# A change to a kernel

A Trainium2 kernel in raw Bass. Each change is traced through the code before it is run; then its result is given, and at the end why.

## The inputs

From the reference program:

~~~python
D_MODEL = 2048
BATCH = 1
SEQ = 256
DEPTH = 1
HEAD_DIM = 128
N_MIX_HEADS = D_MODEL // HEAD_DIM
A_HEADS = N_MIX_HEADS // 4
B_HEADS = (N_MIX_HEADS - A_HEADS) // 2
C_HEADS = N_MIX_HEADS - A_HEADS - B_HEADS
A_DK = HEAD_DIM
A_DV = HEAD_DIM
A_W = A_HEADS * A_DK
B_W = B_HEADS * HEAD_DIM
C_W = C_HEADS * HEAD_DIM
MIX_W = A_W + B_W + C_W
IN_SPLITS = [A_W, A_W, A_W, A_W, B_W, B_W, B_W, B_HEADS, C_W, C_W, C_W]
IN_COLS = sum(IN_SPLITS)
A_CHUNK = 64
B_Q_BLOCK = 128
C_BLOCK = 256
C_TOPK = 3
C_Q_BLOCK = 64
D_FF = 5632
CONV_W = 3
PLE_DIM = 256
EPS = 1e-6
TINY = 1e-30
NEG = -1e30
MIX_WIDTH = D_MODEL
BLOCK = 128
SWA_HEADS = 16
SWA_KV_HEADS = 2
SWA_HEAD_DIM = 64
SWA_GROUP = SWA_HEADS // SWA_KV_HEADS
WINDOW = 128
REL_BUCKETS = 32
REL_MAX_DIST = 128
MLA_HEADS = 8
MLA_Q_RANK = 384
MLA_KV_RANK = 128
MLA_NOPE_DIM = 128
MLA_ROPE_DIM = 64
MLA_V_DIM = 128
MLA_QK_DIM = MLA_NOPE_DIM + MLA_ROPE_DIM
ROPE_THETA = 10000.0
D_FF_2 = 4 * D_MODEL
OFF_SWA_Q = 0
def setup_inputs(seed=0):
    out = dict(first_inputs(seed))
    for name, value in second_inputs(seed + 1).items():
        if name != "x":
            out[name + "_2"] = value
    return out
def setup_inputs(seed=0):
    import zlib
    import numpy as np
    out = dict(_drawn_inputs(seed))
    spreads = {}
    factors = {'attn_norm': 3.946,
     'fox_bf': 4.395,
     'hgrn_onorm': 8.0,
     'fox_qnorm': 8.0,
     'fox_knorm': 8.0,
     'moba_qnorm': 8.0,
     'moba_knorm': 8.0,
     'ffn_norm': 4.233,
     'conv_b': 8.0,
     'ple_norm': 64.0,
     'b_mod_2': 5.096,
     'attn_norm_g_2': 8.0,
     'swa_sinks_2': 200.0,
     'rel_bias_2': 12.301,
     'mla_q_norm_g_2': 31.587,
     'mla_kv_norm_g_2': 38.469,
     'mlp_norm_g_2': 22.836,
     'final_norm_g_2': 21.845}
    for name, (base, spread) in spreads.items():
        noise = np.random.default_rng([zlib.crc32(name.encode()), seed]).standard_normal(out[name].shape)
        drawn = base * np.exp(spread * noise) if base else spread * noise
        out[name] = __import__('jax').numpy.asarray(drawn.astype(out[name].dtype))
    for name, factor in factors.items():
        out[name] = (out[name] * factor).astype(out[name].dtype)
    return out
~~~

## The kernel

This version passes the check below. Parts that the changes do not touch are left out, as marked.

~~~python
from contextlib import ExitStack
import numpy as np
import concourse.bass as bass
from concourse import mybir
F32 = mybir.dt.float32
F32R = mybir.dt.float32r
ACT = mybir.ActivationFunctionType
ALU = mybir.AluOpType
AX = mybir.AxisListType
P = 128
T = 256
DM = 2048
# ... lines 13 to 40 left out
RAW = 4
# ... lines 42 to 53 left out
def stages(*names):
    return {n: i + 1 for i, n in enumerate(names)}
class Counts:
    def __init__(self, eng, **start):
        self.eng, self.n, self.i, self.per = eng, dict(start), None, {}
    def val(self, name, value):
        step = self.per.get(name, 0)
        return value + self.i * step if step else value
    def loop(self, times, body, **per):
        before = dict(self.n)
        with self.eng.Fori(0, times) as i:
            self.i, self.per = i, per
            body()
        up = {k: self.n[k] - before[k] for k in self.n}
        assert all(up[k] == per.get(k, 0) for k in up), (up, per)
        self.i, self.per = None, {}
# ... lines 70 to 77 left out
HA = timed((H_EXP, "exp_nf"), (H_EXP, "lb_exp"), (H_LN, "ln"), (H_SIGQ, "sig_q"),
           *[(H_LV + H_STEP * n + 1, f"exp{m}") for n, m in enumerate(LVL + [128])], (H_GATE, "sig_g"),
           (H_END, "at01"), (H_END + 1, "sq"), (H_END + 2, "rms"))
HV = timed((H_EXP, "lb_d"), (H_LNIN, "ln_in"), (H_SCAN, "w_free_q"), (H_SILUQ, "silu_q"),
           *[(H_LV + H_STEP * n + d, f"{w}{m}") for n, m in enumerate(LVL + [128]) for d, w in ((0, "dec"), (1, "kq"))],
           (H_GATE + 1, "silu_g"), (H_END + 2, "rstd"), (H_END + 4, "done"))
HP = timed(*[(H_LV + H_STEP * n, f"lvl{m}") for n, m in enumerate([0] + LVL + [128])],
           (H_END + 1, "o"), (H_END + 2, "var"), (H_END + 4, "rstd"))
def build(nc, a):
    ctx = ExitStack()
    with ctx:
# ... lines 89 to 91 left out
        def sem(name):
            return ctx.enter_context(nc.semaphore(name))
        raw = at("raw", [P, RAW, 2048], 0)
# ... lines 95 to 104 left out
        tk_a = at("tk_a", [P, 3, T], 140)
        xm = at("xm", [P, KB // 2, 2, T], 144, F32R)
        cum = at("cum", [P, A_H, T], 132)
        gsig = at("gsig", [P, A_H, T], 128)
        sec = at("sec", [P, 37, T], 144)
        xd = at("xd", [P, KB, 2, T + 2], 148, F32R)
        sec2 = at("sec2", [P, U_IN2 + 1, T], 96)
        lat = at("lat", [P, 28, T], 148)
        vlat = at("vlat", [P, 2, MLA_H * HD], 168)
        xlat = at("xlat", [P, 4, 2, T], 136, F32R)
        S0, S1 = 0, 19
        ident = at("ident", [P, P], 181)
        ones = at("ones", [P, P], 181.5)
        dist = at("dist", [P, T], 182)
        causal = at("causal", [P, T], 183)
        par = at("par", [P, NPAR], 184)
        mod = at("mod", [P, 6 * KB], 185.75)
        modp = at("modp", [P, NMOD], 186.25)
        gmod = at("gmod", [P, 2 * KB], 187)
        small = at("small", [P, 64], 187.125)
        stat = lambda J, n: small[:, 8 * (J % 3) + 2 * n:8 * (J % 3) + 2 * n + 2]
        fqt = small[:, 24:24 + 2 * B_H]
        gsc = at("gsc", [P, 2], 187.375)
        T0 = 187.5
        sq = at("sq", [P, 2, 4, T], T0)
        rstd = at("rstd", [P, T + 2], T0 + 9)
        yn = at("yn", [P, 4, T], T0 + 10.25)
        tb = at("tb", [P, 2, T + 2], T0 + 14.5)
        tk = at("tk", [P, 2, T], T0 + 10)
        pin = at("pin", [P, 2, T], T0 + 12)
        crow = at("crow", [KB, P], T0 + 14)
        cexp = at("cexp", [KB, P], T0 + 14.5)
        sqs = at("sqs", [P, 4, T], T0 + 15)
        kk = at("kk", [P, A_H, T], T0)
        kq = at("kq", [P, A_H, T], T0 + 4)
        atd = at("atd", [P, 2, 512], T0 + 8)
        at01 = at("at01", [P, 512], T0 + 12)
        vtok = at("vtok", [P, 2, 512], T0 + 14)
        hmask = at("hmask", [P, 8, P], 128 + 8)
        prob = at("prob", [P, 3, 3 * P], T0)
        probT = at("probT", [P, 2, 3 * P], T0 + 4.5)
        vt = at("vt", [P, 2 * P], T0 + 9)
        vfox = at("vfox", [P, 2, B_H * HD], 144 + 2 * B_H)
        vmoba = at("vmoba", [P, 2, C_H * HD], 144 + 19 + 2 * C_H)
        rtok = small[:, 40:42]
        gtmp = at("gtmp", [B_H, T], T0 + 17)
        fsum = at("fsum", [B_H, T], T0 + 17)
        fkey = at("fkey", [P, T], T0 + 18, F32R)
        hsq = at("hsq", [P, 2, 512], T0)
        hsql = at("hsql", [P, 2, 512], T0 + 6, F32R)
        hsqh = at("hsqh", [P, 2, 512], T0 + 10, F32R)
        hrs = at("hrs", [P, T], T0 + 4)
        hpair = at("hpair", [P, T], T0 + 5, F32R)
        strip = at("strip", [P, 2 * B_H - 1 + P], T0 + 19, F32R)
        apair = at("apair", [P, T], T0 + 1, F32R)
        pick = at("pick", [P, 2 * B_H], T0 + 19.625, F32R)
        hsq4 = at("hsq4", [P, 4, T], 136)
        hvr = at("hvr", [P, 2, T], 142)
        cossin = at("cossin", [P, 2, T], T0 + 17)
        perm = at("perm", [P, 2 * P + MLA_R // 2], T0 + 19)
        rtmp = at("rtmp", [P, 2, T], 98)
        relb = at("relb", [REL + 1, SWA_H], 180.5)
        oneh = at("oneh", [REL + 1, 384], T0 + 12)
        rrow = at("rrow", [SWA_H, 384], T0 + 13.5)
        acc = [[at("acc00", [P, 1024], T0), at("acc01", [P, 1024], T0 + 4)],
               [at("acc10", [P, 1024], T0 + 14), at("acc11", [P, 1024], 176.25)]]
        up = at("up", [P, 2, T], 144)
        yf = at("yf", [P, 2, T], 146)
        hs = at("hs", [P, CH, 2, T], 148, F32R)
        hs2 = [at("hs2a", [P, CH, 2, T], 128, F32R), at("hs2b", [P, CH, 2, T], 64, F32R)]
        y = at("y", [P, KB, T], 96)
        ytok = at("ytok", [P, 2, KB // 2 * P], 128)
        rcol = small[:, 24:26]
        rstd_b = at("rstd_b", [P, T + 2], 146)
        px = at("px", [P, 2, 2, T], 148 + 2 * CH_LAST, F32R)
        hg = at("hg", [P, 2, T + 2], 164)
        cv = at("cv", [P, 2, T], 166.25)
        gel = at("gel", [P, CH, T], 168.25)
        tap_col = lambda n, j, i: par[:, COLS["conv"][0] + 4 * (CH * n + j) + i:COLS["conv"][0] + 4 * (CH * n + j) + i + 1]
        PS = [ctx.enter_context(nc.psum_tensor(f"ps{i}", [P, 512], F32)) for i in range(8)]
# ... lines 185 to 190 stand in the diff
        s_dch = sem("dve_chain")
        s_par, s_p, s_c, s_hm, s_cs, s_cact = map(sem, (
            "params_loaded", "p_loaded", "c_loaded", "hmask_loaded", "cossin_loaded", "c_exp_ready"))
        s_crow, s_cw, s_cb = map(sem, ("c_silu_ready", "c_silu_written", "c_spread"))
        s_x = [sem(f"x_loaded{g}") for g in range(4)]
        s_w0, s_const = sem("first_half_loaded"), sem("constants_loaded")
        s_hc, s_scl, s_tap = sem("low_half_copied"), sem("block_scaled"), sem("last_tap_ready")
        s_ones = sem("ones_ready")
        s_sqr = sem("squares_merged")
        s_w2 = sem("third_half_loaded")
        s_pick, s_fT, s_fq = sem("selectors_ready"), sem("gate_sums_transposed"), sem("gate_sums_by_query")
        s_sh = sem("shift_split")
        s_ch, s_cl = sem("latent_hi_ready"), sem("latent_pair_ready")
        s_sq, s_sqh, s_sqs, s_ssq, s_rms, s_yn, s_yh, s_xs = map(sem, (
            "squares_ready", "squares_halved", "squares_added", "square_sums", "rms_ready", "normed",
            "x_hi_ready", "x_pair_ready"))
        s_ha, s_hv, s_hp = map(sem, ("hgrn_act", "hgrn_dve", "hgrn_pe"))
        s_hsq, s_hss, s_hrms, s_hr, s_hb, s_hn, s_qk = map(sem, (
            "head_squares", "head_square_sums", "head_rms", "head_rstd", "head_rstd_spread",
            "head_normed", "qk_ready"))
        s_hlow = sem("head_squares_low")
        s_accT, s_accx = sem("sums_transposed"), sem("sums_added")
        s_rspread, s_rtok = sem("root_as_columns"), sem("root_by_token_ready")
        s_vT, s_vt, s_fa, s_fv = map(sem, ("v_transposed", "v_tokens", "gate_act", "gate_dve"))
        s_sc, s_lg, s_nm, s_ex, s_pr, s_tr, s_pt, s_pv, s_oe = map(sem, (
            "scores_ready", "scores_taken", "neg_max_ready", "exp_ready", "probs_ready",
            "probs_transposed", "probsT_copied", "pv_ready", "out_taken"))
        s_rl, s_rp, s_rr, s_rw, s_rb = map(sem, (
            "rel_loaded", "rel_rows_psum", "rel_rows_sbuf", "rel_rows_written", "bias_loaded"))
        s_pm, s_kvr = map(sem, ("rope_swapped", "rope_done"))
        s_conv, s_gel, s_hy, s_hh, s_h = map(sem, ("conv_ready", "gelu_ready", "h_ready", "h_hi_ready", "h_pair_ready"))
        s_ps, s_pled = map(sem, ("ple_sigmoid", "ple_added"))
        s_lsq, s_rcol, s_rrow, s_yx = map(sem, ("last_squares", "root_by_token", "root_spread", "x_weighted"))
        s_fin, s_out = map(sem, ("final_ready", "out_stored"))
        s_yT, s_ftok = map(sem, ("first_half_transposed", "first_half_by_token_ready"))
        block = ctx.enter_context(nc.Block())
        cols = lambda name: par[:, COLS[name][0]:COLS[name][0] + COLS[name][1]]
        col = lambda name, k=0: par[:, COLS[name][0] + k:COLS[name][0] + k + 1]
        SH1, SC1, G1, SH2, SC2, G2 = (mod[:, KB * i:KB * (i + 1)] for i in range(6))
        GAIN = {**{n: cols(n) for n in ("attn", "ffn", "ple")}, "attn2": gmod[:, 0:KB], "mlp2": gmod[:, KB:2 * KB]}
        FIRST = {}
        u0 = b0 = 0
        for name, nu, nb in (("A", U_A, 14), ("B", U_B, 16), ("C", U_C, 15), ("out", U_OUT, 16), ("outb", U_OUT, 16),
                             ("ffn1", U_FFN1 - KB // 4, 2 * (D_FF // P) + CH * NC1), ("plep", U_PLEP, 8),
                             ("down1", KB // 4, KB), ("pleg", U_PLEG, 16),
                             ("in2", U_IN2, U_IN2), ("uq", U_UQ, 6), ("ukv", U_UKV, 8),
                             ("out2", U_OUT, 16), ("out2b", U_OUT, 16), ("ffn2", U_FFN2, NC2 * (CH + KB))):
            FIRST[name] = (u0, b0)
            u0 += nu
            b0 += nb
        FIRST["end"] = (u0, b0)
        FREE_AT_END = [(b0 - 4 + n) % 4 for n in range(3)] + [7]
        assert u0 == UNITS
        J_FOX, J_MOBA, J_SWA, J_MLA = 0, B_H, B_H + C_H, B_H + C_H + SWA_H
        J_END = J_MLA + MLA_H
        N_ATTN, N_FFN, N_PLE, N_ATTN2, N_MLP2, N_FINAL = range(6)
        XS = {}
        n = 0
        for name, k in (("attn", 16), ("mix", 16), ("ffn", 16), ("p", 2), ("ple", 16), ("attn2", 16),
                        ("mix2", 16), ("mlp2", 16), ("mlp2n", 16)):
            XS[name] = n
            n += k
        RSTD = {n: rstd_a if n == N_ATTN else rstd_b if n == N_ATTN2 else rstd for n in range(6)}
        def gemm_blocks(kind, h):
            if kind == "full":
                return [(0, [(t, 8 * h + t) for t in range(8)], h == 0, h == 1)]
            if kind == "eight":
                return [(h, [(t, t) for t in range(8)], True, True)]
            if kind == "quad":
                return [(2 * h + b, [(4 * b + k, k) for k in range(4)], True, True) for b in range(2)]
            raise ValueError(kind)
        NBLK = {"full": 1, "eight": 2, "quad": 4}
        XPAIR = [xs[:, k, :, :] for k in range(KB)]
        XFFN = XPAIR[0:8] + [xc[:, k, :, :] for k in range(8)]
        XP = [px[:, k, :, :] for k in range(2)]
        XD = [xd[:, k, :, :] for k in range(KB)]
        XOF = {"attn": XPAIR, "ffn": XFFN, "ple": XPAIR, "attn2": XD, "mlp2": XD}
        SPLIT_COLS = {U_A + U_B - 1: (32, 64), FIRST["in2"][0] + U_IN2 - 1: (64, P)}
        XLAT = [xlat[:, k, :, :] for k in range(4)]
        XMIX = {"out": [xm[:, k, :, :] for k in range(KB // 2)] + XPAIR[8:16], "out2": XPAIR[8:16] + XPAIR[0:8]}
# ... lines 271 to 277 left out
        FIRST_BLOCKS, ENTRY_SUMS = 4, {5: (0, 1), 6: (2,), 7: (3,)}
        MOD_UNIT = 5
        JOB_LAG = 3
        LEVELS = LVL + [128]
        FOX_V, FOX_J, MOBA_N = 8, 13, 2 * U_C - 9
        MIX_AT = 29
        HN_BANK = (4, 5, 7, 6)
        MOBA_J = 1
        REL_AT, VT_AT, LAT, SWA_EARLY = 24, 8, 21, 8
        MLA_J = 2
        SQ_EIGHT, SQ_QUAD, SQ_PLE = 5, 3, 10
        SUMS = lambda n: n + 3 if n else 0
        summed_to = lambda n, i=0: sqs[:, n % 2, :] if n else sqs[:, i, :]
        MERGES = lambda n: 3 * (n - 1) if n else 0
        def share(n, i, first, end):
            i, m = i - first, end - first
            return range(n * i // m, n * (i + 1) // m) if 0 <= i < m else ()
        normed_in = lambda u: share(KB, u, 3, 14)
        LATE_MODS = 18
        POOL_MODS = NMOD - LATE_MODS
        fox_steps = lambda i: share(B_H + JOB_LAG, i, FOX_J, MOBA_N)
        moba_steps = lambda i: share(C_H + JOB_LAG, i, MOBA_J, 2 * U_OUT - 1)
        SWA_STEP = [9, 10, 12, 13, 15, 16, 18, 19, 24, 25, 27, 28, 30, 31, 33, 34, 35, 36, 37]
        swa_steps = lambda i: [s for s, at_half in enumerate(SWA_STEP) if at_half == i]
        mla_steps = lambda i: share(MLA_H + JOB_LAG, i, MLA_J, 2 * U_OUT - 1)
        out_taken = lambda steps, i: [j - JOB_LAG for j in steps(i) if j >= JOB_LAG]
        qt = lambda t: slice(t * P, (t + 1) * P)
        into = lambda j: strip[:, 2 * B_H - 1 - j:2 * B_H - 1 - j + P]
        spread = lambda j: pick[:, j:j + 1].to_broadcast([P, P])
        low_rows = lambda n: slice(32, 32 + n)
        acc_cols = lambda t, first, n: acc[t][first // 1024][:, first % 1024:first % 1024 + n]
        part = lambda t: slice(P * t, P * (2 * t + 1))
        keys = lambda t: P * (t + 1)
        TOK = {}
        for first, n, tile in ((8, A_H, vtok), (U_A + 2 * B_H, B_H, vfox), (U_A + U_B + 2 * C_H, C_H, vmoba)):
            for k in range(4):
                TOK[first + k] = (tile, 0, 512, k, 4)
            for k in range(n - 4):
                TOK[first + 4 + k] = (tile, 512, T, k, 2)
        TOK_BANKS = {512: 2, T: 1}
        assert all(n in (4, 6) for n in (A_H, B_H, C_H))
        def fox_job(h):
            return dict(scores=lambda t: [(sec[:, S0 + h, qt(t)], sec[:, S0 + B_H + h, 0:keys(t)]),
                                          (spread(h), fkey[:, 0:keys(t)])],
                        bias=causal, scale=1.0, slope=None, sink=None, row=lambda t: fqt[:, B_H * t + h:B_H * t + h + 1],
                        v=[vfox[:, q, h * P:(h + 1) * P] for q in range(2)], rows=slice(0, P), out=mix[:, A_H + h, :])
        def moba_job(h):
            return dict(scores=lambda t: [(sec[:, S1 + h, qt(t)], sec[:, S1 + C_H + h, 0:keys(t)])],
                        bias=dist, scale=None, slope=SLOPES[h], sink=None,
                        v=[vmoba[:, q, h * P:(h + 1) * P] for q in range(2)], rows=slice(0, P), out=mix[:, A_H + B_H + h, :])
        SWA_V, SWA_K, SWA_Q, CQ, CKV, KR = 0, (1, U_IN2), (2, 3, 4, 5, 10, 11, 12, 13), 6, 9, 14
        KR_HALF, KEY_ROWS = (KR, U_IN2), (slice(0, MLA_R), slice(MLA_R, P))
        QN, QR, KN, VN = 0, 8, 12, 20
        LATENT_BANKS = [2 if key else 1 for key in KEY_HALVES]
        FIRST_KEY = KEY_HALVES.index(1)
        _dst = [iter([lat[:, o + q:o + q + 2, :].rearrange("p a t -> p (a t)") for o, n in parts for q in range(0, n, 2)])
                for parts in (((QR, 4), (QN, 8)), ((VN, 8), (KN, 8)))]
        assert 168 == 148 + VN
        LATENT_DST = [[next(_dst[key]) for _ in range(1 + key)] for key in KEY_HALVES]
        VALUE_HALF = {n: g for g, n in enumerate([n for n, key in enumerate(KEY_HALVES) if key][0:2])}
        for n, g in VALUE_HALF.items():
            LATENT_DST[n] = [vlat[:, t, 512 * g:512 * (g + 1)] for t in range(2)]
        ROPE = [sec2[:, KR, :]] + [lat[:, QR + q, :] for q in range(4)]
        ROPE_AT = 5
        def swa_job(h):
            r = slice(SWA_D * (h % 2), SWA_D * (h % 2) + SWA_D)
            assert SWA_KV == 2 and 2 * SWA_D == P
            return dict(scores=lambda t: [(sec2[:, SWA_Q[h // 2], qt(t)], sec2[:, SWA_K[h % 2], 0:keys(t)])],
                        bias=tbias[:, h, ::-1], scale=SWA_D ** -0.5, slope=None, sink=col("sink", h),
                        v=[vt[:, qt(q)] for q in range(2)], rows=r, out=mix[r, h // 2, :])
        def mla_job(h):
            return dict(scores=lambda t: [(lat[:, QN + h, qt(t)], lat[:, KN + h, 0:keys(t)]),
                                          (lat[:, QR + h // 2, qt(t)], sec2[:, KR_HALF[h % 2], 0:keys(t)])],
                        bias=causal, scale=(MLA_N + MLA_R) ** -0.5, slope=None, sink=None,
                        v=[vlat[:, q, h * P:(h + 1) * P] for q in range(2)], rows=slice(0, P), out=mix[:, 8 + h, :])
        @block.sync
        def _(sp):
            def load_x(g):
                sp.dma_start(x[:, 4 * g:4 * g + 4, :], a["x"][:, 4 * g:4 * g + 4, :]).then_inc(s_x[g], 16)
            sp.dma_start(par[:, :], a["par"]).then_inc(s_par, 16)
            load_x(0)
            sp.dma_start(raw[:, 0, 0:1024], a["w"][0, :, 0:1024]).then_inc(s_w0, 16)
            load_x(1)
            sp.dma_start(raw[:, 0, 1024:2048], a["w"][0, :, 1024:2048]).then_inc(s_raw[0], 16)
            sp.dma_start(raw[:, 1, 0:1024], a["w"][1, :, 0:1024]).then_inc(s_w2, 16)
            sp.dma_start(raw[:, 1, 1024:2048], a["w"][1, :, 1024:2048]).then_inc(s_raw[1], 16)
            load_x(2)
            load_x(3)
            for u in range(2, RAW):
                sp.dma_start(raw[:, u, :], a["w"][u, :, :]).then_inc(s_raw[u], 16)
            for dst, src in ((ident[:, :], a["ident"]), (dist[:, :], a["dist"]), (causal[:, :], a["causal"])):
                sp.dma_start(dst, src).then_inc(s_const, 16)
            sp.dma_start(hmask[:, :, :], a["hmask"]).then_inc(s_hm, 16)
# ... lines 371 to 384 stand in the diff
                             ytok[:, q, :].rearrange("p (a t) -> p a t", t=T)).then_inc(s_out, 16)
                for k, n in ((8, 4),) if q == 0 else ((12, 2), (14, 2)):
                    sp.wait_ge(s_fin, (k + n) // 2 - 4)
                    sp.dma_start(a["out"][:, k:k + n, :], y[:, k:k + n, :]).then_inc(s_out, 16)
            sp.wait_ge(s_out, 80)
        @block.gpsimd
        def _(pool):
            pool.dma_start(crow[:, :], a["c"]).then_inc(s_c, 16)
            pool.wait_ge(s_raw[1], 16)
            for n in range(MOD_SLOTS):
                pool.dma_start(modraw[:, n, :], a["wmod"][n, :, :]).then_inc(s_modl[n], 16)
            pool.wait_ge(s_crow, 1)
            pool.dma_start(c_dram, crow[:, :]).then_inc(s_cw, 16)
            pool.wait_ge(s_cw, 16)
            pool.dma_start(cb[:, :], bass.AP(tensor=c_dram.tensor, offset=0, ap=[[0, P], [1, KB * P]])).then_inc(s_cb, 16)
            with pool.Fori(0, POOL_MODS // MOD_SLOTS - 1) as i:
                for n in range(MOD_SLOTS):
                    pool.wait_ge(s_modu, i * MOD_SLOTS + n + 1)
                    pool.dma_start(modraw[:, n:n + 1, :],
                                   a["wmod"][bass.ds(i * MOD_SLOTS + (MOD_SLOTS + n), 1), :, :]
                                   .rearrange("a p n -> p a n")).then_inc(s_modl[n], 16)
            def mod_loads(m0, m1):
                for m in range(m0, m1):
                    pool.wait_ge(s_modu, m - MOD_SLOTS + 1)
                    pool.dma_start(modraw[:, m % MOD_SLOTS, :], a["wmod"][m, :, :]).then_inc(s_modl[m % MOD_SLOTS], 16)
            pool.wait_ge(s_xs, XS["p"] + 2)
            pool.dma_start(relb[:, :], a["rel"]).then_inc(s_rl, 16)
            pool.dma_start(oneh[:, :], a["oneh"]).then_inc(s_rl, 16)
            mod_loads(POOL_MODS, POOL_MODS + MOD_SLOTS)
            pool.wait_ge(s_rr, 1)
            pool.dma_start(rel_dram, rrow[:, :]).then_inc(s_rw, 16)
            pool.wait_ge(s_rw, 16)
            pool.wait_ge(s_used, 2 * FIRST["in2"][0])
            for g in range(4):
                src = bass.AP(tensor=rel_dram.tensor, offset=g * 4 * 384, ap=[[1, P], [384, 4], [1, T]])
                pool.dma_start(tbias[:, 4 * g:4 * g + 4, :], src).then_inc(s_rb, 16)
            mod_loads(POOL_MODS + MOD_SLOTS, POOL_MODS + 2 * MOD_SLOTS)
            pool.wait_ge(s_ssq, SUMS(N_ATTN2 + 1))
            pool.dma_start(cossin[:, :, :], a["cossin"]).then_inc(s_cs, 16)
            pool.dma_start(perm[:, :], a["perm"]).then_inc(s_cs, 16)
            mod_loads(POOL_MODS + 2 * MOD_SLOTS, NMOD)
        @block.tensor
        def _(pe):
            c, low_next = Counts(pe, h=0, b=0, hp=0), [False]
            def high_run(kind, src, half, hh, b, opens):
                hi = wh[:, hh % HS, :]
                pe.wait_ge(s_round, c.val("h", hh + 1))
                for bi, tiles, first, last in gemm_blocks(kind, half):
                    if opens and first and b + bi >= 4:
                        pe.wait_ge(s_evac, c.val("b", b + bi - 3))
                    for n, (t, k) in enumerate(tiles):
                        m = nc.tensor.matmul(PS[(b + bi) % 4][:, :], hi[:, t * P:(t + 1) * P], src[k].rearrange("p a t -> p (a t)"),
                                             start=opens and first and n == 0, stop=last and n == len(tiles) - 1,
                                             skip_group_check=True)
                return m
            def low_run(kind, src, half, hh, b, opens):
                lo = wl[:, hh % HS, :]
                pe.wait_ge(s_split, c.val("h", hh + 1))
                for bi, tiles, first, last in gemm_blocks(kind, half):
                    if opens and first and b + bi >= 4:
                        pe.wait_ge(s_evac, c.val("b", b + bi - 3))
                    for n, (t, k) in enumerate(tiles):
                        m = nc.tensor.matmul(PS[(b + bi) % 4][:, 0:T], lo[:, t * P:(t + 1) * P], src[k][:, 0, :],
                                             start=opens and first and n == 0, stop=last and n == len(tiles) - 1,
                                             skip_group_check=True)
                return m
            def paired_unit(kind, src):
                hh, b = c.n["h"], c.n["b"]
                runs = (low_run, high_run) if low_next[0] else (high_run, low_run)
                for n, run in enumerate(runs):
                    for half in range(2):
                        m = run(kind, src, half, hh + half, b, n == 0)
                        if n == 1:
                            m.then_inc(s_used, 1)
                low_next[0] = not low_next[0]
                c.n["h"] += 2
                c.n["b"] += NBLK[kind]
            def unit(kind, src, xwait=None, between=None, joined=False, split=False, paired=False):
                if paired:
                    paired_unit(kind, src)
                    return
                low_next[0] = False
                for half in range(2):
                    if between:
                        between(half)
                    hh, b = c.n["h"], c.n["b"]
                    pe.wait_ge(s_split if joined or split else s_round, c.val("h", hh + 1))
                    hi, lo = wh[:, hh % HS, :], wl[:, hh % HS, :]
                    for bi, tiles, first, last in gemm_blocks(kind, half):
                        if first and b + bi >= 4:
                            pe.wait_ge(s_evac, c.val("b", b + bi - 3))
                        out = PS[(b + bi) % 4]
                        for n, (t, k) in enumerate(tiles):
# ... lines 478 to 489 left out
                            elif joined:
# ... lines 491 to 496 left out
                        if not joined and not split:
                            pe.wait_ge(s_split, c.val("h", hh + 1))
                            for n, (t, k) in enumerate(tiles):
# ... lines 500 to 504 left out
            def token_unit(u, between):
                tile, at_col, width, e, of = TOK[u]
                ks = 1024 // width
                for half in range(2):
                    between(half)
                    hh, b = c.n["h"], c.n["b"]
                    pe.wait_ge(s_split, hh + 1)
# ... lines 512 to 618 left out
            def first_blocks():
                for h in range(2 * FIRST_BLOCKS):
# ... lines 621 to 625 left out
                    if h:
                        pe.wait_ge(s_split, h + 1)
                    for g in range(2):
# ... lines 629 to 646 left out
                        if h == 0:
                            pe.wait_ge(s_split, 1)
# ... lines 649 to 690 left out
            def down(buf):
                c.n["hp"] += CH
                pe.wait_ge(s_h, c.n["hp"])
                for g in range(4):
# ... lines 695 to 697 left out
                    for e in range(4):
                        hh = c.n["h"]
                        pe.wait_ge(s_split, hh + 1)
# ... lines 701 to 741 left out
            for _ in range(2 * U_PLEP):
                hh, b = c.n["h"], c.n["b"]
                pe.wait_ge(s_split, hh + 1)
# ... lines 745 to 798 left out
            for n in range(2 * (U_UQ + U_UKV)):
# ... lines 800 to 814 left out
                        nc.tensor.matmul(PS[4 + r % 2][:, 0:T], perm[:, 0:P], ROPE[r], start=True, stop=True).then_inc(s_pm, 1)
                if n == FIRST_KEY:
                    pe.wait_ge(s_cl, 4)
                hh, b, nb = c.n["h"], c.n["b"], LATENT_BANKS[n]
                pe.wait_ge(s_split, hh + 1)
                src = XLAT[3:4] if KEY_HALVES[n] else XLAT[0:3]
                for q in range(nb):
                    pe.wait_ge(s_evac, b + q - 3)
                    if n in VALUE_HALF:
                        out, xh, xl = PS[(b + q) % 4], src[0][:, 0, qt(q)], src[0][:, 1, qt(q)]
                        hi, lo = wh[:, hh % HS, 0:512], wl[:, hh % HS, 0:512]
                        nc.tensor.matmul(out[:, :], xh, hi, start=True, stop=False)
                        nc.tensor.matmul(out[:, :], xh, lo, start=False, stop=False)
                        m = nc.tensor.matmul(out[:, :], xl, hi, start=False, stop=True)
                        continue
                    for r in range(2):
                        out = PS[(b + q) % 4][:, r * T:(r + 1) * T]
                        for k, pair in enumerate(src):
                            t = (2 * q + r) * len(src) + k
                            hi, lo = wh[:, hh % HS, t * P:(t + 1) * P], wl[:, hh % HS, t * P:(t + 1) * P]
                            nc.tensor.matmul(out, hi, pair[:, 0, :], start=k == 0, stop=False)
                            nc.tensor.matmul(out, hi, pair[:, 1, :], start=False, stop=False)
                            m = nc.tensor.matmul(out, lo, pair[:, 0, :], start=False, stop=k == len(src) - 1)
                m.then_inc(s_used, 1)
                c.n["h"] += 1
                c.n["b"] += nb
            def mla(i):
                if i == MLA_J:
                    pe.wait_ge(s_evac, FIRST["out2"][1])
                for j in mla_steps(i):
                    if j == 0:
                        pe.wait_ge(s_kvr, len(ROPE))
                    job_step(J_MLA, mla_job, MLA_H, j)
            eights("mix2", XMIX["out2"], mla)
            pe.wait_ge(s_sh, 4)
            ups(XD, name="mlp2", late_sums=N_MLP2, joined=True, paired=False)
            ups(XD, joined=True, paired=False)
            pe.wait_ge(s_xs, XS["mlp2n"] + KB)
            for _ in range(NC2 // 2 - 1):
                for q in range(2):
                    down_rows(hs2[q])
                    ups(XPAIR)
            down_rows(hs2[0])
            c.n["hp"] += CH
            pe.wait_ge(s_h, c.n["hp"])
            def token_sums(src, first, last):
                for t in range(2):
                    m = nc.tensor.matmul(PS[4 + t][:, 0:1], src[:, qt(t)], ones[:, 0:1], start=first, stop=last)
                m.then_inc(s_ssq, 1)
            for u in range(KB // 2):
                unit("eight", hpairs(hs2[1]), paired=u < KB // 2 - 2)
            assert c.n["h"] == 2 * UNITS and c.n["b"] == FIRST["end"][1]
            pe.wait_ge(s_sqs, SUMS(N_FINAL) + 1)
            token_sums(summed_to(N_FINAL), True, False)
            for k in range(4):
                pe.wait_ge(s_lsq, k + 1)
                token_sums(sq[:, 1, (k + 2) % 4, :], False, k == 3)
            def by_token(n):
                t, g = divmod(n, 2)
                for k in range(4):
                    m = nc.tensor.transpose(PS[FREE_AT_END[n]][:, k * P:(k + 1) * P], y[:, 4 * g + k, qt(t)], ident[:, :])
                m.then_inc(s_yT, 1)
            pe.wait_ge(s_yx, KB // 2)
            pe.wait_ge(s_evac, FIRST["end"][1] - 1)
            by_token(0)
            by_token(1)
            pe.wait_ge(s_rcol, 1)
            for t in range(2):
                m = nc.tensor.matmul(PS[6][:, qt(t)], rcol[:, t:t + 1].to_broadcast([P, P]), ident[:, :], start=True, stop=True)
            m.then_inc(s_rrow, 1)
            by_token(2)
            by_token(3)
        @block.scalar
        def _(act):
            c, SCALED_OF = Counts(act, h=0, b=0, t=0, g=0, y=0, k=0, a=0, u=0), []
            def rnd(h):
                if h < 2 * UNITS:
                    u = h // 2
                    if h == 0:
                        act.wait_ge(s_w0, 16)
                    elif h == 2:
                        act.wait_ge(s_w2, 16)
# ... lines 897 to 904 stand in the diff
                                         ACT.Copy).then_inc(s_round, 1)
            def step(after=None, between=None, first=None, late=None):
                for q in range(2):
                    if first and q == 0:
                        first()
                    rnd(c.n["h"] + LOOK)
                    c.n["h"] += 1
                    if after and q == 0:
                        after()
                    if late and q == 1:
                        late()
                    if between:
                        between(q)
            def half_copy(tmps):
                u = c.n["u"]
                c.n["u"] += 1
                if u in TOK:
                    width, e, of = TOK[u][2:]
                    c.n["b"] += TOK_BANKS[width] if e == of - 1 else 0
                    return
                n = c.n["a"]
                act.wait_ge(s_used, c.val("h", c.n["h"]))
                slots = tmps.shape[1]
                if n >= slots:
                    act.wait_ge(s_scl, SCALED_OF[n - slots] + 1)
                nc.scalar.activation(tmps[:, n % slots, :], PS[c.n["b"] % 4][:, T:2 * T], ACT.Copy).then_inc(s_hc, 1)
                SCALED_OF.append(c.n["t"])
                c.n["a"] += 1
                c.n["t"] += 1
                c.n["b"] += 1
            low_half = lambda: half_copy(tk)
            low_half_a = lambda: half_copy(tk_a)
            def steps(n):
                for _ in range(n):
                    step()
            def latent_take(n):
                b, q = FIRST["uq"][1] + sum(LATENT_BANKS[:n]), LATENT_BANKS[n] - 1
                act.wait_ge(s_used, c.n["h"])
                act.wait_ge(s_evac, b + q)
                nc.scalar.activation(LATENT_DST[n][q], PS[(b + q) % 4][:, :], ACT.Copy).then_inc(s_evac, 1)
            def squares(n, g):
                if n == 0 and g >= 2:
                    act.wait_ge(s_sqs, g - 1)
                elif g >= 2:
                    act.wait_ge(s_sqr, MERGES(n) + g - 1)
                elif n:
                    act.wait_ge(s_sqs, SUMS(n))
                nc.scalar.activation(sq[:, g % 2, :, :], x[:, 4 * g:4 * g + 4, :], ACT.Square).then_inc(s_sq, 1)
            def early_squares(n, i, first, every, ready):
                g, r = divmod(i - first, every)
                if r == 0 and 0 <= g < 3:
                    ready(g)
                    squares(n, g)
            def root_table():
                nc.scalar.activation(small[:, 36:37], col("eps"), ACT.Sqrt)
            def root(n):
                act.wait_ge(s_ssq, SUMS(n + 1))
                nc.scalar.activation(RSTD[n][:, 0:T], PS[4][:, 0:T], ACT.Sqrt, scale=1.0 / DM, bias=col("eps")).then_inc(s_rms, 1)
            def hi_x(name, ks):
                for k in ks:
                    nc.scalar.activation(XOF[name][k][:, 0, 0:T], x[:, k, :], ACT.Copy, scale=GAIN[name][:, k:k + 1]
                                         ).then_inc(s_yh, 1)
            def shift_hi(n, shift):
                act.wait_ge(s_mod, n + 1)
                nc.scalar.activation(xd[:, :, 0, T:T + 2], shift.unsqueeze(2).to_broadcast([P, KB, 2]), ACT.Copy
                                     ).then_inc(s_sh, 1)
            def hi_normed(ks):
                for k in ks:
                    act.wait_ge(s_yn, k + 1)
                    nc.scalar.activation(xs[:, k, 0, :], yn[:, k % 4, :], ACT.Identity, bias=SH2[:, k:k + 1]
                                         ).then_inc(s_yh, 1)
            def his(phase, dsts, srcs):
                act.wait_ge(s_used, 2 * FIRST[phase][0])
                for d, s in zip(dsts, srcs):
                    nc.scalar.activation(d[:, 0, :], s, ACT.Copy).then_inc(s_yh, 1)
            def add_bias(phase, j, dst, fn=ACT.Identity):
                act.wait_ge(s_scl, SCALED[phase] + j + 1)
                nc.scalar.activation(dst, tb[:, j % 2, 0:T], fn, bias=tb[:, j % 2, T:T + 1]).then_inc(s_evac, 1)
            def head_norm(m, s0, i):
                if 0 <= i < 3:
# ... lines 985 to 1156 left out
            def gates(n=CH, first=None, after=None, rooted=None):
                for j in range(n):
                    if j == 0:
                        step(first=first, after=after)
                    elif rooted is not None and j == 1:
                        step(first=low_half)
                    elif rooted is not None and j == 2:
# ... lines 1164 to 1346 left out
        def _(dve):
# ... lines 1348 to 1353 left out
            def sub(h):
                if h < 2 * UNITS:
                    dve.wait_ge(s_round, c.val("h", h + 1))
                    if h // 2 in SPLIT_COLS:
                        o, e = SPLIT_COLS[h // 2]
                        high = wh[:, h % HS, :].rearrange("p (k c) -> p k c", c=P)[:, :, o:e]
                        full = raw[:, (h // 2) % RAW, (h % 2) * 1024:(h % 2 + 1) * 1024].rearrange("p (k c) -> p k c", c=P)
                        nc.vector.tensor_tensor(high, full[:, :, o:e], high.bitcast(F32), ALU.subtract).then_inc(s_split, 1)
                        return
                    nc.vector.tensor_tensor(wl[:, h % HS, :], raw[:, (h // 2) % RAW, (h % 2) * 1024:(h % 2 + 1) * 1024],
                                            wh[:, h % HS, :].bitcast(F32), ALU.subtract).then_inc(s_split, 1)
# ... lines 1365 to 1542 left out
            def job_step(j0, make, n, j):
                if j < n:
# ... lines 1545 to 1548 left out
                    for t in range(2):
# ... lines 1550 to 1552 left out
                        elif d["slope"] is None:
# ... lines 1554 to 2049 left out
def kernel(**inputs):
# ... lines 2051 to 2131 left out
    for h, key in enumerate(KEY_HALVES):
# ... lines 2133 to 2200 left out
~~~

## The check

Each version is built for the chip and then run in the instruction-level simulator with its race detector on. The run must end, and the outputs must be finite and agree with the reference within bounds. A version can fail by a data race, a semaphore race, a deadlock, NaN or inf, wrong values, a read of memory that it has not written, or a refusal by the build. The simulator fills memory that was never written with NaN and refuses most reads of bytes that still belong to an earlier tile. The race detector takes semaphore waits and drains, with what follows from them, as order. Queue order serves between TensorE's matmuls and transposes, except in the row-tile case below; on another engine it does not order a compute instruction's write after an earlier compute instruction's read, whatever the distance. It also counts as data races, when nothing orders them, two engines on one PSUM bank and 32-partition quadrant, reads included; two matmuls from different row tiles of one tiling mode into one bank and quadrant; and two Pool instructions in which different Q7 cores both read or both write the same 16 partitions, the cores being counted from each operand's start partition. A wait on an engine's compute instruction covers its earlier compute instructions. Most reads of SBUF or PSUM bytes last written under another tensor's name are refused, padding included.

## Change 1, to the kernel above

~~~diff
--- before.py
+++ after.py
@@ -185,6 +185,7 @@
         rel_dram = nc.dram_tensor("rel_rows", [SWA_H, 384], F32, kind="Internal").ap()
         c_dram = nc.dram_tensor("c_silu", [KB, P], F32, kind="Internal").ap()
         s_raw = [sem(f"raw_loaded{i}") for i in range(RAW)]
+        s_second = [sem(f"second_half_loaded{i}") for i in range(RAW)]
         s_round, s_split, s_used, s_evac = map(sem, ("hi_rounded", "lo_ready", "half_used", "block_taken"))
         s_modl = [sem(f"mod_loaded{i}") for i in range(MOD_SLOTS)]
         s_modu, s_mod = sem("mod_used"), sem("mod_ready")
@@ -371,14 +372,16 @@
             rounds, rest = divmod(UNITS - RAW, RAW)
             with sp.Fori(0, rounds) as i:
                 for r in range(RAW):
-                    sp.wait_ge(s_split, i * (2 * RAW) + 2 * r + 2)
-                    sp.dma_start(raw[:, r:r + 1, :],
-                                 a["w"][bass.ds(i * RAW + (RAW + r), 1), :, :].rearrange("a p n -> p a n")
-                                 ).then_inc(s_raw[r], 16)
+                    for q, loaded in enumerate((s_raw, s_second)):
+                        sp.wait_ge(s_split, i * (2 * RAW) + 2 * r + q + 1)
+                        sp.dma_start(raw[:, r:r + 1, 1024 * q:1024 * (q + 1)],
+                                     a["w"][bass.ds(i * RAW + (RAW + r), 1), :, 1024 * q:1024 * (q + 1)]
+                                     .rearrange("a p n -> p a n")).then_inc(loaded[r], 16)
             for r in range(rest):
                 u = RAW * (rounds + 1) + r
-                sp.wait_ge(s_split, 2 * (u - RAW) + 2)
-                sp.dma_start(raw[:, r, :], a["w"][u, :, :]).then_inc(s_raw[r], 16)
+                for q, loaded in enumerate((s_raw, s_second)):
+                    sp.wait_ge(s_split, 2 * (u - RAW) + q + 1)
+                    sp.dma_start(raw[:, r, 1024 * q:1024 * (q + 1)], a["w"][u, :, 1024 * q:1024 * (q + 1)]).then_inc(loaded[r], 16)
             for q in range(2):
                 sp.wait_ge(s_ftok, 2 * q + 2)
                 sp.dma_start(a["out"][:, 4 * q:4 * q + 4, :],
@@ -897,8 +900,9 @@
                     elif h in (1, 3):
                         act.wait_ge(s_raw[u], 16)
                     elif h % 2 == 0:
-                        v = 16 * (u // RAW + 1)
-                        act.wait_ge(s_raw[u % RAW], v + c.i * (c.per["h"] * 16 // (2 * RAW)) if c.per else v)
+                        act.wait_ge(s_raw[u % RAW], 16 * (u // RAW + 1))
+                    elif u >= RAW:
+                        act.wait_ge(s_second[u % RAW], 16 * (u // RAW))
                     if h >= HS:
                         act.wait_ge(s_used, c.val("h", h - HS + 1))
                     nc.scalar.activation(wh[:, h % HS, :], raw[:, u % RAW, (h % 2) * 1024:(h % 2 + 1) * 1024],
~~~

### Trace

1. The diff, hunk by hunk.
 - Hunk 1 adds `s_second`, a list of RAW = 4 semaphores named `second_half_loaded0..3`.
 - Hunk 2, the sync loop: each reload of a `raw` slot (one 2048-column DMA on `s_raw[r]`) becomes two 1024-column DMAs, on `s_raw[r]` and `s_second[r]`. The `s_split` threshold of the first half drops from 2r+2 to 2r+1, plus 8i.
 - Hunk 2, the rest loop: the same split with static indices.
 - Hunk 3, `rnd` on the scalar engine: the even-h wait on `s_raw` loses its loop term, and odd h with u >= RAW now waits on `s_second[u % RAW]`.

2. New semaphores. Four are added. The Trainium skill gives 256 hardware semaphores per NeuronCore. The printed `sem` calls are fewer than the 256 on the core, of which some are reserved, though the `timed` helper and some other lines are not printed. SBUF does not grow, since `raw` keeps its shape.

3. Is each new DMA operand legal? The destination `raw[:, r:r+1, 0:1024]` is [128, 1, 1024]. The source is `a["w"][ds, :, 0:1024]`, rearranged from `a p n` to `p a n`, which is also [128, 1, 1024]. The partition dimension leads on the SBUF side and the last dimension is a contiguous 4 KiB run. The rest loop has [128, 1024] on both sides. Shapes and dtypes match.

4. Do the new reloads overwrite bytes still being read? For i = 0, r = 0, q = 0 the wait is `s_split >= 1`. That value comes from `sub(0)`, which reads `raw[:, 0, 0:1024]` after `dve.wait_ge(s_round, ...1)`, and `s_round` = 1 comes from the activation that read the same columns. Both readers are therefore finished. For q = 1 the wait is 2, which covers `sub(1)` on columns 1024:2048. For i = 1, r = 2, q = 0 the wait is 8 + 4 + 1 = 13, that is `sub(12)`, the first half of unit 6, which sits in slot 2. The rest loop for unit u waits 2(u-4)+q+1, the same rule. As far as the bytes in `raw` go, these overwrites are ordered after their readers.

5. Do the reload counts match what `rnd` waits for? Slot 0 at u = 4: `s_raw[0]` gets 16 from the initial load and 16 from the first half of unit 4, so `16 * (4 // 4 + 1)` = 32 is the right total. `s_second[0]` gets its first 16 from unit 4, and `16 * (u // RAW)` = 16 agrees. At u = 8 the totals are 48 and 32, which also agree. For h = 5 and 7 (u = 2, 3) neither branch waits. Those units were loaded whole by `sp.dma_start(raw[:, u, :], ...)`, and h = 4 and 6 wait 16 for the whole row earlier on the same engine. No total is unreachable, so these counts give no hang.

6. Units 0 and 1 are loaded differently, which raises a question about the semaphore itself. At the start:
 - `raw[:, 0, 0:1024]` increments `s_w0`;
 - `raw[:, 0, 1024:2048]` increments `s_raw[0]`;
 - `raw[:, 1, 0:1024]` increments `s_w2`;
 - `raw[:, 1, 1024:2048]` increments `s_raw[1]`.

 So in the first round `s_raw[0]` stands for the second half, while the reloads make it stand for the first half. Can the reload of unit 4 be issued while the initial DMA on `s_raw[0]` is still outstanding?

7. Follow the chain into the first trip of `Fori`. SP issues the reload of `raw[:, 0, 0:1024]` with `.then_inc(s_raw[0], 16)` after `s_split >= 1`. `sub(0)` needs `s_round >= 1`. `rnd(0)` needs only `act.wait_ge(s_w0, 16)`; at h = 0 the `s_used` wait does not apply. Nothing in this chain waits for `s_raw[0]`. The wait for it is in `rnd(1)`, `act.wait_ge(s_raw[u], 16)`, which comes after `rnd(0)` and which `s_split = 1` does not imply.

8. Does SP issue order close it? The initial second-half DMA is issued earlier on SP, followed by `x`, more weights, constants and `hmask`. The Trainium skill's DMA page says completion is not FIFO per issuing engine, and that two DMAs sharing a semaphore in flight can let a wait pass before the earlier one has landed. SP has no wait in the printed lines between that DMA and the `s_split` wait. Issue order does not close the question.

9. The consequence. `act.wait_ge(s_raw[0], 16)` at h = 1 may be met by a mixture: some increments from unit 0's second-half load and some from unit 4's first-half load. With HWDGE, engines post +1 independently, so 16 can be reached while part of `raw[:, 0, 1024:2048]` is missing. That is a wait which different increments can meet, and behind it lies an unordered read of those columns.

10. How did the earlier threshold behave? It waited `s_split >= 2`, meaning `sub(1)`, which follows `rnd(1)`, which had already waited for `s_raw[0] >= 16`. The initial increments were therefore complete before the second DMA on that semaphore was issued. Lowering the threshold to 1 removes exactly that order.

11. Slot 1 repeats the fault. The reload of unit 5's first half waits `s_split >= 3`, meaning `sub(2)`; `rnd(2)` waits `s_w2`. The initial `s_raw[1]` load is awaited only in `rnd(3)`. The gpsimd queue's `pool.wait_ge(s_raw[1], 16)` is also unordered with the new increments. Slots 2 and 3 are clean: `sub(4)` and `sub(6)` follow waits for their whole-row `s_raw` loads.

12. From the second round on, does `s_raw[r]` have one DMA in flight? The reload for u = 8 waits `s_split >= 9`, `sub(8)`, which follows `rnd(8)` with its `s_raw[0] >= 32`. That orders it after unit 4's DMA, given the earlier totals. `s_second[0]` likewise: unit 8's second half waits `sub(9)`, after `rnd(9)` waited 16. Steady state is ordered when `rnd` is unrolled.

13. The removed loop term. `16*(u//RAW+1)` is a Python constant, so inside a `Counts.loop` on the scalar engine later trips would wait only for the first trip's value, and `s_second` would have the same weakness. Whether the scalar engine uses such a loop is in lines left out, so this stays an open second risk and does not carry the verdict.

14. Could an unseen wait on DVE before `sub(0)` close step 7? Lines 1348 to 1353 and 1365 to 1542 are left out. Only a wait that follows from the completion of the initial `s_raw[0]` load would help, and none is printed. Slot 1 would need a similar one before `sub(2)`.

15. Weighing. Byte ownership in `raw`, the totals and the shapes hold. The first fault met is at the start of the first `Fori` trip: `s_raw[0]` receives increments from unit 4's first half while the wait for unit 0's second half is not ordered before them. `s_raw[1]` follows. The order is missing on every schedule, whether or not the data happens to land in time. The possible stale loop wait ranks behind. The forecast is a semaphore race on `raw_loaded0` or `raw_loaded1`.

Verdict before the run: it fails with a semaphore race (chance of passing: 7 in 100).

### Result

The version failed with a semaphore race.

~~~text
SemaphoreRace: Activation (I-15611) waits for semaphore $100 raw_loaded0 >= 16, which can be met by SP (I-142) (incremented it to 16) and also by SP (I-171) (incremented it to 32): on hardware the wait may pass after either.
~~~

## Trying a fix

Steps 7 to 11 found this: the Activation wait `raw_loaded0 >= 16` is `rnd(1)`, SP I-142 is unit 0's second half, and I-171, reaching 32, is unit 4's first half. In slots 0 and 1 `s_raw` must keep counting second halves; step 13's loop term returns.

~~~diff
--- before.py
+++ after.py
@@ -373,5 +373,5 @@
             with sp.Fori(0, rounds) as i:
                 for r in range(RAW):
-                    for q, loaded in enumerate((s_raw, s_second)):
+                    for q, loaded in enumerate((s_raw, s_second) if r > 1 else (s_second, s_raw)):
                         sp.wait_ge(s_split, i * (2 * RAW) + 2 * r + q + 1)
                         sp.dma_start(raw[:, r:r + 1, 1024 * q:1024 * (q + 1)],
@@ -380,5 +380,5 @@
             for r in range(rest):
                 u = RAW * (rounds + 1) + r
-                for q, loaded in enumerate((s_raw, s_second)):
+                for q, loaded in enumerate((s_raw, s_second) if r > 1 else (s_second, s_raw)):
                     sp.wait_ge(s_split, 2 * (u - RAW) + q + 1)
                     sp.dma_start(raw[:, r, 1024 * q:1024 * (q + 1)], a["w"][u, :, 1024 * q:1024 * (q + 1)]).then_inc(loaded[r], 16)
@@ -900,8 +900,10 @@
                     elif h in (1, 3):
                         act.wait_ge(s_raw[u], 16)
-                    elif h % 2 == 0:
-                        act.wait_ge(s_raw[u % RAW], 16 * (u // RAW + 1))
+                    elif (h % 2 == 0) == (u % RAW > 1):
+                        v = 16 * (u // RAW + 1)
+                        act.wait_ge(s_raw[u % RAW], v + c.i * (c.per["h"] * 16 // (2 * RAW)) if c.per else v)
                     elif u >= RAW:
-                        act.wait_ge(s_second[u % RAW], 16 * (u // RAW))
+                        v = 16 * (u // RAW)
+                        act.wait_ge(s_second[u % RAW], v + c.i * (c.per["h"] * 16 // (2 * RAW)) if c.per else v)
                     if h >= HS:
                         act.wait_ge(s_used, c.val("h", h - HS + 1))
~~~

In slots 0 and 1 the next increment of `s_raw` now follows `sub(1)` or `sub(3)`, hence the wait for 16 in `rnd(1)` or `rnd(3)`. Unit 4 then waits for `s_second[0]` at 16 and `s_raw[0]` at 32, both reachable. Slots 2 and 3 keep their totals, and the Pool wait keeps its meaning. The remaining risk is a left-out line that waits on `s_raw` or reads `raw` outside `rnd` and `sub`. A pass is likely. Chance of passing: 88 in 100.

The patched version passed the check.

The run confirms that the message is gone and no second fault shows; the patched version was not run on a chip. The patch cures the fault: thresholds and split reloads stay, so it gives up nothing and adds no order. "must keep counting second halves" is too strong: moving the initial second halves to `s_second`, with its totals and Pool's wait, would also do. The returned loop term rests on left-out lines.

## Why change 1 failed

The rule, from the message, is that a wait must not be one that different increments can meet. Before the change the reload of slot 0 waited for `sub(1)`, which follows `rnd(1)`, so the initial load on `s_raw[0]` had already been awaited.

A chip could be harmed (not run). The Trainium skill's DMA page says two DMAs in flight on one semaphore can fill a count before the first has landed, and reports stale partitions from it on trn2.

The trace in hindsight. The forecast of the trace was right. Step 7 decided it, and step 10 named the order that threshold 2 had given.

Step 4's 8 + 4 + 1 = 13, step 5's 32 and 16 at u = 4, and step 12's 9 for unit 8 all recount.

Step 14 rested on left-out DVE lines; the message settles it for slot 0. For slot 1, step 11's account fits the code, but the message names only slot 0. Step 13's doubt about the removed loop term also rests on left-out lines. The patched version puts the term back together with the cure, so its pass does not show whether the term was needed.

To carry over. When the wait before a DMA is weakened, as when a split lets one part go earlier, check for each semaphore it increments, where a wait takes less than the total, that the earlier DMA on that semaphore has been awaited on the new, shorter chain, including startup loads that use the semaphore for different bytes.
